# A change to a kernel

A Trainium2 kernel in raw Bass. Each change is traced through the code before it is run; then its result is given, and at the end why.

## The inputs

From the reference program:

~~~python
D_MODEL = 1024
BATCH = 1
SEQ = 128
DEPTH = 2
DEC_BATCH = 1
DEC_SEQ = 256
PAST_LEN = 128
GRID_W = 64
CHUNK = 128
Q_BLOCK = 128
SGU_GROUPS = 4
SGU_WIDTH = 256
MLA_HEADS = 4
MLA_Q_LORA = 256
MLA_KV_LORA = 128
MLA_NOPE = 64
MLA_ROPE = 32
MLA_V = 64
NA_HEADS = 4
NA_HEAD_DIM = 64
NA_WIN_ROWS = 8
NA_WIN_COLS = 16
DIFF_HEADS = 4
DIFF_QK_DIM = 64
DIFF_V_DIM = 2 * DIFF_QK_DIM
N_BRANCHES = 4
PEER_HEADS = 8
PEER_N_KEYS = 128
PEER_N_EXPERTS = PEER_N_KEYS * PEER_N_KEYS
PEER_KEY_DIM = 256
PEER_TOPK = 16
PEER_TOKEN_BLOCK = 128
ROPE_THETA = 10000.0
LN_EPS = 1e-6
NEG_BIG = -1e30
DEEPNORM_ALPHA = (2 * DEPTH) ** 0.25
DEEPNORM_BETA = (8 * DEPTH) ** -0.25
SPLITS = (SGU_WIDTH, SGU_WIDTH,
          MLA_Q_LORA, MLA_KV_LORA, MLA_ROPE,
          NA_HEADS * NA_HEAD_DIM, NA_HEADS * NA_HEAD_DIM, NA_HEADS * NA_HEAD_DIM,
          DIFF_HEADS * 2 * DIFF_QK_DIM, DIFF_HEADS * 2 * DIFF_QK_DIM, DIFF_HEADS * DIFF_V_DIM)
IN_WIDTH = sum(SPLITS)
~~~

The reference program's inputs, by name, type and shape:

~~~text
x_prompt: float32 [1, 128, 1024]
x_sample: float32 [1, 256, 1024]
cache_mla_ckv: float32 [1, 2, 128, 128]
cache_mla_krope: float32 [1, 2, 128, 32]
cache_na_k: float32 [1, 2, 128, 4, 64]
cache_na_v: float32 [1, 2, 128, 4, 64]
cache_diff_k: float32 [1, 2, 128, 4, 128]
cache_diff_v: float32 [1, 2, 128, 4, 128]
c: float32 [1, 1024]
c_ctx: float32 [1024]
w_mod: float32 [2, 1024, 6144]
b_mod: float32 [2, 6144]
w_in: float32 [2, 1024, 3232]
sgu_norm_g: float32 [2, 256]
sgu_w: float32 [2, 4, 128, 128]
sgu_b: float32 [2, 4, 128]
mla_q_norm_g: float32 [2, 256]
mla_w_uq: float32 [2, 256, 384]
mla_kv_norm_g: float32 [2, 128]
mla_w_ukv: float32 [2, 128, 512]
na_rpb: float32 [2, 4, 15, 31]
diff_lambda_q1: float32 [2, 64]
diff_lambda_k1: float32 [2, 64]
diff_lambda_q2: float32 [2, 64]
diff_lambda_k2: float32 [2, 64]
diff_norm_g: float32 [2, 128]
w_branch_a: float32 [2, 256, 1024]
w_branch_b: float32 [2, 256, 1024]
w_branch_c: float32 [2, 256, 1024]
w_branch_d: float32 [2, 512, 1024]
w_gate: float32 [2, 1024, 4096]
b_gate: float32 [2, 4096]
w_out: float32 [2, 1024, 1024]
ln1_g: float32 [2, 1024]
ln1_b: float32 [2, 1024]
peer_w_q: float32 [2, 1024, 2048]
peer_subkeys: float32 [2, 8, 2, 128, 128]
peer_u: float32 [2, 16384, 1024]
peer_v: float32 [2, 16384, 1024]
ln2_g: float32 [2, 1024]
ln2_b: float32 [2, 1024]
~~~

## The kernel

This version passes the check below. Parts that the changes do not touch are left out, as marked.

~~~python
from contextlib import ExitStack
import math
import numpy as np
import concourse.bass as bass
from concourse import mybir
F32 = mybir.dt.float32
I32 = mybir.dt.int32
U32 = mybir.dt.uint32
ALU = mybir.AluOpType
ACT = mybir.ActivationFunctionType
AX = mybir.AxisListType
P = 128
D = 1024
KD = D // P
DEPTH = 2
NT = 3
GRID_W = 64
EPS = 1e-6
ALPHA = (2 * DEPTH) ** 0.25
HEADS = 4
NOPE, ROPE, MV = 64, 32, 64
MQK = NOPE + ROPE
NA_D = 64
DQK, DV = 64, 128
PH, TOPK, NKEYS = 8, 16, 128
NEXP = NKEYS * NKEYS
KSEL = PH * TOPK
NEG_BIG = -1e30
LOWEST = -3.0e38
IN_W = 3232
AU, AV, CQ, CKV, KR, NQ, NK, NV, DQ, DK, DVO = 0, 256, 512, 768, 896, 928, 1184, 1440, 1696, 2208, 2720
C_CKV, C_KR, C_NK, C_NV, C_DK, C_DV, C_W = 0, 128, 160, 416, 672, 1184, 1696
OUT_A, OUT_B, OUT_C, OUT_D = 0, 256, 512, 768
R_SG, R_KVG, R_DG, R_LAM, R_L1G, R_W = 0, 256, 384, 512, 768, 2816
C_BM, C_BG, C_SB, C_QG, C_LI, C_LO, C_L2, COLS = 0, 48, 80, 84, 86, 88, 89, 105
K_ID, K_MA, K_IO, K_C16, K_S16, K_C32, K_S32, K_EPS, K_ON, K_W = 0, 128, 384, 400, 432, 464, 528, 592, 593, 594
W_SLOT = 1024
W_RING = 6
TT_FIRST = [0, 3, 7, 11]
B_NQ, B_NK, B_DQ, B_DK, TT_BLOCKS = 3, 5, 7, 11, 15
TT_SRC = [[CQ, CQ + 128, CKV], [NQ, NQ + 128, NK, NK + 128],
          [DQ + 128 * i for i in range(4)], [DK + 128 * i for i in range(4)]]
TT_CACHE = {0: [(2, C_CKV)], 1: [(2, C_NK), (3, C_NK + 128)], 3: [(i, C_DK + 128 * i) for i in range(4)]}
BRANCH_K = [2, 2, 2, 4]
HEAD_LAG = 2
P_BUFS = 6
SMALL_UQ, SMALL_KV = 0, 1
S_UKV, S_SW = 0, 512
STAGES = [(0, (0,)), (0, (1, 2)), (1, (0,)), (1, (1, 2))]
LATENT, CONTEXT = (1, 3), (0, 2)
EXPERT_TILES = [(0, 0), (0, 1), (0, 2), (1, 0), (1, 1), (1, 2)]
TILE_NO = {lt: n for n, lt in enumerate(EXPERT_TILES)}
TILES = len(EXPERT_TILES)
ALL_EXPERTS = KSEL * TILES
SMALL = 8
TIGHT = (0, 3)
def pair(n):
    return 2 if n in TIGHT else 1
STEP_EXPERTS = [tuple(range(KSEL * n + k, KSEL * n + k + pair(n))) for n in range(TILES) for k in range(0, KSEL, pair(n))]
ALL_STEPS = len(STEP_EXPERTS)
STEP_OF = {e: g for g, es in enumerate(STEP_EXPERTS) for e in es}
FIRST_STEP = [STEP_OF[KSEL * n] for n in range(TILES)] + [ALL_STEPS]
def done_at(tight, packed):
    out = []
    for g, es in enumerate(STEP_EXPERTS):
        n = es[0] // KSEL
        at = g + (tight if n in TIGHT else packed)
        out.append(max(at, out[-1] + (g == FIRST_STEP[n])) if out else at)
    return out
GELU_AT, WTS_AT, DIAG_AT, SUM_AT = done_at(1, 1), done_at(2, 1), done_at(3, 2), done_at(4, 2)
PLACES = SUM_AT[-1] + 1
def steps_at(when):
    out = [[] for _ in range(PLACES)]
    for p, g in enumerate(when):
        out[g].append(p)
    return out
GELU_IN, WTS_IN, DIAG_IN, SUM_IN = steps_at(GELU_AT), steps_at(WTS_AT), steps_at(DIAG_AT), steps_at(SUM_AT)
V_LAG = 6
U_SMALL, V_SMALL = 4, 7
RINGS = U_SMALL + V_SMALL
MORE = 5
PACKED = RINGS // 2 + MORE
MORE_AT = 13184
def row_slots():
    slot, use, before, uses, last = {}, {}, {}, {}, {}
    for n in range(TILES):
        for k in range(KSEL):
            e = KSEL * n + k
            if n in TIGHT:
                takes = [("u", e, k % U_SMALL, (k % U_SMALL,)), ("v", e, U_SMALL + k % V_SMALL, (U_SMALL + k % V_SMALL,))]
            else:
                takes = [("uv", e, RINGS + k % PACKED, (2 * (k % PACKED), 2 * (k % PACKED) + 1))]
            for what, e, at, cells in takes:
                key = (what, e)
                slot[key] = at
                uses[at] = use[key] = uses.get(at, 0) + 1
                before[key] = [x for i, x in enumerate(last.get(c) for c in cells) if x and x not in [last.get(c) for c in cells[:i]]]
                for c in cells:
                    last[c] = key
    return slot, use, before
ROW_SLOT, ROW_USE, ROW_BEFORE = row_slots()
def rows_of_dot(e):
    return ("u" if e // KSEL in TIGHT else "uv", e)
def rows_of_sum(e):
    return ("v" if e // KSEL in TIGHT else "uv", e)
M_BANKS = 6
HEAD_GROUPS = 4
HG = PH // HEAD_GROUPS
TOPK_PIECES = 15
BEST_PIECE = 11
def spread(ap, axis, n):
    shape = list(ap.shape)
    shape[axis] = n
    return ap.broadcast_to(shape)
def heads_of(m):
    return [(i, kind, h) for kind in "BCD" for i in range(len(STAGES[m][1])) for h in range(HEADS)]
def head_step(m, w):
    heads = heads_of(m)
    scores = [("s", m, w, n) for n in range(2 if heads[w][1] == "D" else 1)] if w < len(heads) else []
    pt = [("pt", m, w - HEAD_LAG)] if 0 <= w - HEAD_LAG < len(heads) else []
    o = [("o", m, w - HEAD_LAG - 1)] if w > HEAD_LAG else []
    return scores, pt + o
def branch_items(m, b):
    ot = [("ot", m, b, k) for k in range(BRANCH_K[b])]
    out = []
    for half in range(2):
        gates = [("gate", m, b, 4 * half + n) for n in range(4)]
        products = [("br", m, b, 4 * half + n) for n in range(4)]
        if half == 0:
            out += {0: ot, 3: gates + ot}.get(b, ot + gates) + products
        else:
            out += gates + products
    if b == 3:
        out[len(out) // 2:len(out) // 2] = [("ln1_rows", m)] + [("gb", m, q) for q in range(2)]
    return out
def gates_first(m):
    return [("gate", m, 0, n) for n in range(4)]
def middle_order(m):
    heads = heads_of(m)
    per = len(heads) // 3
    for w in range(len(heads) + HEAD_LAG + 1):
        p = min(w // per, 2)
        i = w - p * per
        scores, rest = head_step(m, w)
        if i == 0:
            wait = HEAD_LAG + 1 if p else 0
            steps = per if p < 2 else per + HEAD_LAG + 1
            late = [x for x in branch_items(m, p) if x not in gates_first(m)]
            share = [[] for _ in range(steps)]
            for n, x in enumerate(late):
                share[wait + n * (steps - wait) // len(late)].append(x)
        yield from scores
        yield from share[i]
        yield from rest
def mod_stage(l):
    return CONTEXT[l]
def modt(l, j):
    return ("modt", mod_stage(l), j, l)
def mod_by_vector(l, j):
    return l == 0 and j >= 4
def mod_items(l, parts):
    out, parts = [], list(parts)
    for n, j in enumerate(parts):
        if mod_by_vector(l, j):
            out += [("macc", mod_stage(l), j, k, l) for k in range(2)] + [modt(l, j)]
        else:
            out += [("mod", mod_stage(l), j, l)] + ([modt(l, parts[n - 1])] if n else [])
    return out if mod_by_vector(l, parts[-1]) else out + [modt(l, parts[-1])]
def stage_items(m):
    l, tiles = STAGES[m]
    T = len(tiles)
    blocks = T + (m in LATENT)
    out = [("begin", m)]
    if m in CONTEXT:
        out += mod_items(l, range(4))
    out += [("hT", m, i, q) for i in range(T) for q in range(2)]
    for j in range(7):
        out += [("proj", m, j, i) for i in range(T)]
        if m in CONTEXT:
            out += ([modt(l, 3 + j)] if j else [])
            if j < 6:
                out += [("macc", m, 4 + j, k, l) for k in range(2)] if mod_by_vector(l, 4 + j) else [("mod", m, 4 + j, l)]
    out += [("norms", m)] + gates_first(m)
    out += [("sgu", m, i) for i in range(T)]
    out += [("tt", m, i, g) for i in range(blocks) for g in range(4) if i < T or g in TT_CACHE]
    out += [("mq", m, i) for i in range(T)]
    out += [("kv", m, b) for b in range(blocks)]
    out += [("mqt", m, i) for i in range(T)]
    out += [("mkt", m, b) for b in range(blocks)]
    out += list(middle_order(m)) + [("outs", m)] + branch_items(m, 3)
    out += [("mix", m, j, i) for j in range(2) for i in range(T)]
    for i in range(T):
        out += [("ln1", m, i)] + [("h2T", m, i, q) for q in range(2)]
    out += [("h2", m, i, q) for i in range(T) for q in range(2)]
    for c in range(16):
        out.append(("pq", m, c))
        if m in CONTEXT and c == 3:
            out += mod_items(l, [10]) + mod_items(l, [11])
    out += [("ps", m, i, q) for i in range(T) for q in range(4)]
    out += [("topk", m, i, g, n) for i in range(T) for g in range(HEAD_GROUPS) for n in range(TOPK_PIECES)]
    return out
def work():
    stages = [stage_items(m) for m in range(len(STAGES))]
    latent = STAGES[1][1]
    def proj(j):
        return [("proj", 1, j, i) for i in range(len(latent))]
    begin = [("begin", 1)] + [("hT", 1, i, q) for i in range(len(latent)) for q in range(2)]
    early = begin + [x for j in range(7) for x in proj(j)] + gates_first(1)
    behind = {("proj", 0, 1, 0): begin, gates_first(0)[-1]: proj(0), ("outs", 0): proj(1), ("ln1", 0, 0): proj(2),
              ("ps", 0, 0, 3): proj(3)}
    first = stages[0].index(("topk", 0, 0, 1, 0))
    out, late = [], stages[0][first:]
    for x in stages[0][:first]:
        out += [x] + behind.get(x, [])
    rest = proj(4) + proj(5) + proj(6) + gates_first(1)
    step = -(-len(late) // len(rest))
    for n, x in enumerate(rest):
        out += [x] + late[step * n:step * (n + 1)]
    out += [x for x in stages[1] if x not in early] + stages[2] + stages[3]
    assert len(out) == len(set(out)) == sum(len(x) for x in stages)
    return out
WORK = work()
PLACE = {x: n for n, x in enumerate(WORK)}
def cost(x):
    T = len(STAGES[x[1]][1])
    return {"mod": 7, "modt": 1, "macc": 6, "hT": 1, "proj": 7, "norms": 12 * T, "gate": 1.8 * T, "sgu": 1, "tt": 1,
            "mq": 2, "kv": 1, "mqt": 1, "mkt": 1, "s": 1.5, "pt": 1, "o": 1, "ot": 1, "br": 0.6 * T, "outs": 8, "gb": 1.5,
            "mix": 7, "ln1": 9, "h2T": 2, "h2": 1, "pq": 1.8 * T, "ps": 1, "topk": 12 / HEAD_GROUPS}.get(x[0], 0)
def deal(first, last, steps):
    total = sum(cost(x) for x in WORK[first:last])
    out, done, n = [], 0.0, first
    for i in range(len(steps)):
        while n < last and done < total * (i + 1) / len(steps):
            done += cost(WORK[n])
            n += 1
        out.append(n)
    return out
def schedule():
    at = [0] * PLACES
    begin = [PLACE[("begin", m)] for m in range(4)] + [len(WORK)]
    spare, start = 24, 4
    for m in CONTEXT:
        n0 = TILE_NO[(STAGES[m][0], 0)]
        lo = FIRST_STEP[n0]
        body = range(lo + (start if m else 0), FIRST_STEP[n0 + 1])
        first = begin[m + 1] if m else PLACE[("topk", m, 0, 1, 3)]
        for n in range(lo, body.start):
            at[n] = begin[m + 1]
        for n, place in zip(body, deal(first, PLACE[("topk", m + 1, 0, 0, 0)], body)):
            at[n] = place
        first, last = PLACE[("topk", m + 1, 0, 1, 2)], begin[min(m + 3, 4)]
        body = range(FIRST_STEP[n0 + 1], FIRST_STEP[n0 + (3 if m == 0 else 2)] - spare)
        for n, place in zip(body, deal(first, last, body)):
            at[n] = place
        for n in range(body.stop, min(FIRST_STEP[n0 + 3] + start, PLACES)):
            at[n] = last
    assert at == sorted(at)
    return at
def finish_items(n):
    return [("fsum", n)] + [("fg", n, q) for q in range(2)] + [("fin", n)] + [("fl", n, q) for q in range(4)]
FINISH_AT = {SUM_AT[FIRST_STEP[n + 1] - 1]: n for n in range(TILES)}
def program():
    at, g, out = schedule(), 0, []
    for place in range(len(WORK) + 1):
        while g < len(at) and at[g] <= place:
            out.append(("step", g))
            if g in FINISH_AT:
                out += finish_items(FINISH_AT[g])
            g += 1
        out += WORK[place:place + 1]
    return out
PROGRAM = program()
LATENT_SHARE = {"proj": (1, 1), "mix": (1, 1), "pq": (1, 1), "gate": (1, 1), "br": (1, 1), "ps": (1, 1), "h2": (1, 1),
                "s": (2, 3), "pt": (2, 3), "o": (2, 3), "ot": (2, 3), "tt": (2, 3), "kv": (2, 3), "mqt": (2, 3), "mkt": (2, 3)}
def vector_sums():
    at, out = schedule(), []
    for e in range(ALL_EXPERTS):
        k, place = e % KSEL, at[SUM_AT[STEP_OF[e]]]
        x = WORK[place] if place < len(WORK) else ("end", -1)
        n, of = LATENT_SHARE.get(x[0], (0, 1)) if x[1] in LATENT else (0, 1) if x[0] in ("topk", "norms", "ln1") else (1, 4)
        out.append(SMALL <= k and (k + 1) * n // of > k * n // of)
    return out
VECTOR_SUM = vector_sums()
def by_vector(e):
    return VECTOR_SUM[e]
SUM_NO, _sums = [], {True: 0, False: 0}
for _e in range(ALL_EXPERTS):
    SUM_NO.append(_sums[by_vector(_e)])
    _sums[by_vector(_e)] += 1
def sums_before(e, vector):
    return sum(by_vector(i) == vector for i in range(e))
XN_NO, _made = {}, 0
for _x in WORK:
    if _x[0] == "begin":
        for _i in range(len(STAGES[_x[1]][1])):
            _made += 1
            XN_NO["hT", _x[1], _i] = _made
    elif _x[0] == "ln1":
        _made += 1
        XN_NO["h2T", _x[1], _x[2]] = _made
EXPERT_WORK = ("step", "fsum", "fg", "fin", "fl")
FIXED_BY = {"proj": "a", "gate": "a", "sgu": "v", "mq": "v", "kv": "a", "mqt": "v", "mkt": "a", "pt": "a", "ot": "a",
            "gb": "a", "o": "v", "br": "v", "mix": "v", "fg": "a", "fl": "v"}
def evacuator(x):
    kind = x[0]
    if kind in ("hT", "h2T", "h2", "ps"):
        return "av"[x[3] % 2]
    if kind == "pq":
        return "av"[x[2] % 2]
    if kind in ("mod", "modt"):
        return "a" if x[3] else "v"
    if kind == "tt":
        return "v" if x[3] == 0 else "a"
    if kind == "s":
        i, what, h = heads_of(x[1])[x[2]]
        return "v" if what == "C" and x[1] in LATENT else "p"
    return FIXED_BY[kind]
NO_PSUM = ("begin", "macc", "norms", "outs", "ln1_rows", "ln1", "topk", "step", "fsum", "fin")
ITEMS = [x for x in PROGRAM if x[0] not in NO_PSUM]
INDEX = {x: n for n, x in enumerate(ITEMS)}
EVAC_BY = [evacuator(x) for x in ITEMS]
EVAC_COUNT = []
_seen = {"v": 0, "a": 0, "p": 0}
for _w in EVAC_BY:
    _seen[_w] += 1
    EVAC_COUNT.append(_seen[_w])
ROWS = [x[1:] for x in WORK if x[0] == "s"]
ROW_NO = {x: n for n, x in enumerate(ROWS)}
LOCAL = {x: n - ROW_NO[(x[0], 0, 0)] for n, x in enumerate(ROWS)}
D_HEADS = [x for x in ROWS if heads_of(x[0])[x[1]][1] == "D" and x[2] == 0]
C_HEADS = [x for x in ROWS if heads_of(x[0])[x[1]][1] == "C" and x[0] in LATENT]
SLOTS = []
for _x in WORK:
    _m = _x[1]
    if _x[0] == "mod":
        SLOTS += [("mod", _m, _x[3], _x[2], q) for q in range(4)]
    elif _x[0] == "macc":
        SLOTS += [("mod", _m, _x[4], _x[2], 2 * _x[3] + q) for q in range(2)]
    elif _x[0] == "proj" and _x[3] == 0:
        SLOTS += [("in", _m, _x[2], q) for q in range(4)]
    elif _x[0] == "sgu" and _x[2] == 0:
        SLOTS += [("small", _m, SMALL_KV), ("small", _m, SMALL_UQ)]
    elif _x[0] == "gate":
        SLOTS += [("gate", _m, _x[2], _x[3])]
    elif _x[0] == "br" and _x[3] % 4 == 0:
        SLOTS += [("branch", _m, _x[2], _x[3] // 4, q) for q in range(BRANCH_K[_x[2]] // 2)]
    elif _x[0] == "mix" and _x[3] == 0:
        SLOTS += [("out", _m, _x[2], q) for q in range(4)]
    elif _x[0] == "pq":
        SLOTS += [("pq", _m, _x[2])]
    elif _x[0] == "ps" and _x[2:] == (0, 0):
        SLOTS += [("sub", _m, q) for q in range(2)]
SLOT_OF = {s: n for n, s in enumerate(SLOTS)}
HEAD_SLOTS = W_RING + RINGS * D // W_SLOT
HEAD_LAST = max(n for n, s in enumerate(SLOTS) if s[1] == 0)
W_PLACE, W_USE, W_BEFORE, _last = [], [], [], {}
for _n, _s in enumerate(SLOTS):
    _p = _n % (HEAD_SLOTS if _n <= HEAD_LAST else W_RING)
    W_PLACE.append(_p)
    W_USE.append(1 + W_PLACE[:-1].count(_p))
    W_BEFORE.append(_last.get(_p))
    _last[_p] = _n
PART_NO, _parts = {}, 0
for _s in SLOTS:
    if _s[0] in ("in", "out") or _s[0] == "mod" and not mod_by_vector(_s[2], _s[3]):
        if _s[-1] < 3:
            _parts += 1
            PART_NO[_s] = _parts
def last_item(s):
    m, T = s[1], len(STAGES[s[1]][1])
    if s[0] == "mod":
        return ("modt" if mod_by_vector(s[2], s[3]) else "mod", m, s[3], s[2])
    if s[0] == "in":
        return ("proj", m, s[2], T - 1)
    if s[0] == "small":
        return ("mq", m, T - 1) if s[2] == SMALL_UQ else ("kv", m, T - 1 + (m in LATENT))
    if s[0] == "gate":
        return s
    if s[0] == "branch":
        of = BRANCH_K[s[2]] // 2
        return ("br", m, s[2], 4 * s[3] + 4 // of * (s[4] + 1) - 1)
    if s[0] == "out":
        return ("mix", m, s[2], T - 1)
    if s[0] == "pq":
        return s
    return ("ps", m, T - 1, 2 * s[2] + 1)
PACK = ([("mod", j, q) for j in range(12) for q in range(4)] + [("in", j, q) for j in range(7) for q in range(4)]
        + [("small", q) for q in range(2)] + [("gate", b, n) for b in range(4) for n in range(8)]
        + [("branch", b, h, q) for b in range(4) for h in range(2) for q in range(BRANCH_K[b] // 2)]
        + [("out", j, q) for j in range(2) for q in range(4)] + [("pq", c) for c in range(16)] + [("sub", q) for q in range(2)])
PACK_OF = {s: n for n, s in enumerate(PACK)}
def slot_width(s):
    if s[0] == "small" and s[2] == SMALL_UQ:
        return 768
    if s[0] == "in":
        return 2 * min(512, IN_W - 512 * s[2])
    return W_SLOT
class Views:
    def __init__(self, work, words, T, base):
        latent = T == 2
        N, blocks = T * P, T + latent
        keys = blocks * P
        at = [base]
        def take(n):
            at[0] += n
            return at[0] - n
        def region(o, n):
            assert o + n <= words
            return work[:, o:o + n]
        self.T, self.N, self.blocks = T, N, blocks
        self.hT = region(take(KD * N), KD * N).rearrange("p (k n) -> p k n", k=KD)
        po = take(T * IN_W)
        self.proj = region(po, T * IN_W).rearrange("p (t n) -> p t n", t=T)
        to = take(TT_BLOCKS * keys)
        self.TT = region(to, TT_BLOCKS * keys).rearrange("p (b n) -> p b n", b=TT_BLOCKS)
        self.hold = region(to + B_DQ * keys, 2048 if latent else 256)
        self.VB = region(take(blocks * 256), blocks * 256).rearrange("p (b n) -> p b n", b=blocks)
        self.MQT = region(take(HEADS * N), HEADS * N).rearrange("p (h n) -> p h n", h=HEADS)
        self.MKT = region(take(HEADS * keys), HEADS * keys).rearrange("p (h n) -> p h n", h=HEADS)
        if latent:
            co = take(C_W)
            self.cache = region(co, C_W)
        mo = take(KD * N)
        self.merged = region(mo, KD * N).rearrange("p (k n) -> p k n", k=KD)
        self.MQ = region(mo, T * 384).rearrange("p (t n) -> p t n", t=T)
        self.KB = region(mo + T * 384, blocks * 384).rearrange("p (b h n) -> p b h n", b=blocks, h=HEADS)
        assert T * 384 + blocks * 384 <= KD * N
        so = take(4 * N)
        self.sg = region(so, 4 * N).rearrange("p (n q) -> p n q", n=4)
        if latent:
            outT = [to, to + 2 * N, to + B_NQ * keys, to + B_DQ * keys]
            assert 4 * N <= 3 * keys
            self.nbs = region(take(768), 768).rearrange("p (r n) -> p r n", r=2)
            self.turn = self.nbs.rearrange("p r n -> p (r n)")
            extra = take(2 * 384)
            self.PB = [self.proj[:, r // 2, DQ + 384 * (r % 2):DQ + 384 * (r % 2) + 384] for r in range(4)]
            self.PB += [region(extra + 384 * r, 384) for r in range(2)]
            self.PT = [region(co + o, 384).rearrange("p (b n) -> p b n", b=3) for o in (0, C_DK)]
            bo = take(2048)
            assert bo >= MORE_AT + 2 * MORE * D and to + T * D <= HEAD_BASE
            self.bias = region(bo, 2048).rearrange("p (t h n) -> p t h n", t=2, h=HEADS)
# ... lines 442 to 467 left out
M_WORDS = 25952
HEAD_BASE = 10560
def build(nc, a, outs):
    with ExitStack() as ctx:
        def sb(name, words, dt=F32):
            return ctx.enter_context(nc.sbuf_tensor(name, [P, words], dt))
        def sem(name):
            return ctx.enter_context(nc.semaphore(name))
# ... lines 476 to 486 left out
        bi = sb("bi", 256, U32)[:, :].rearrange("p (r n) -> p r n", r=2)
        gates = sb("gates", NT * KSEL)
        experts = sb("experts", NT * KSEL, I32)
        h2a = sb("h2a", D)
        acc = sb("acc", D)
# ... lines 492 to 494 left out
        wts = sb("wts", SMALL)
        ring = sb("ring", RINGS * D)
        psum = ctx.enter_context(nc.psum_tensor("psum", [P, 8, 512], F32))
        ident = consts[:, K_ID:K_ID + P]
        ones = consts[:, K_ON:K_ON + 1]
        VIEW = [Views(work, M_WORDS, len(tiles), 0 if m else HEAD_BASE) for m, (_, tiles) in enumerate(STAGES)]
        def pair_of_rows(key):
            c = 2 * (ROW_SLOT[key] - RINGS) * D
            return ring[:, c:c + 2 * D] if c + 2 * D <= RINGS * D else work[:, MORE_AT + c - 2 * (RINGS // 2) * D:MORE_AT + c - 2 * (RINGS // 2) * D + 2 * D]
        def row(what, e):
            if e // KSEL in TIGHT:
                c = ROW_SLOT[(what, e)] * D
                return ring[:, c:c + D]
            both = pair_of_rows(("uv", e))
            return both[:, 0:D] if what == "u" else both[:, D:2 * D]
        def weights(n, width):
            p = W_PLACE[n]
            if p < W_RING:
                return wring[:, p * W_SLOT:p * W_SLOT + width]
            return ring[:, (p - W_RING) * W_SLOT:(p - W_RING) * W_SLOT + width]
        def h2_of(t):
            return h2a[:, :] if t == 0 else VIEW[LATENT[0]].h2[:, t - 1, :]
# ... lines 517 to 529 left out
        best_ready, gate_exp, experts_ready = sem("best_ready"), sem("gate_exp"), sem("experts_ready")
        got = [sem(f"got{i}") for i in range(RINGS + PACKED)]
        dots_ready, gelu_ready, wts_ready, diags_made, rows_added, rows_acc = (
            sem(n) for n in ("dots_ready", "gelu_ready", "wts_ready", "diags_made", "rows_added", "rows_acc"))
        sums_ready, sums_free = sem("sums_ready"), sem("sums_free")
        def bank(name):
            return psum[:, INDEX[name] % M_BANKS, :]
        def full(eng, name):
            eng.wait_ge(psum_full, INDEX[name] + 1)
        def evacuated(eng, name):
            n = INDEX[name]
            eng.wait_ge({"v": dve_evac, "a": act_evac, "p": probs_ready}[EVAC_BY[n]], probs_count(name) if EVAC_BY[n] == "p" else EVAC_COUNT[n])
        def probs_count(name):
            return ROW_NO[name[1:]] + 1
        def all_evacuated(eng, names_):
            for who in "va":
                last = [n for n in names_ if EVAC_BY[INDEX[n]] == who]
                if last:
                    evacuated(eng, max(last, key=lambda n: INDEX[n]))
        def key_blocks(m):
            return list(range(VIEW[m].blocks))
        with nc.Block() as block:
# ... lines 552 to 579 left out
            def _(pe):
                pe.wait_ge(setup_loaded, 16 * 7)
                pe.wait_ge(silu_done, 1)
                def slot(s, k):
                    n = SLOT_OF[s]
                    pe.wait_ge(w_ready[W_PLACE[n]], 16 * W_USE[n])
                    return weights(n, slot_width(s)).rearrange("p (k n) -> p k n", k=k)
                def room(name):
                    if INDEX[name] >= M_BANKS:
                        evacuated(pe, ITEMS[INDEX[name] - M_BANKS])
                    return bank(name)
                def expert_step(g):
                    for e in [e for p in SUM_IN[g] for e in STEP_EXPERTS[p] if not by_vector(e)]:
                        if e % KSEL == 0 and e:
                            pe.wait_ge(sums_free, e // KSEL)
                        pe.wait_ge(got[ROW_SLOT[rows_of_sum(e)]], 16 * ROW_USE[rows_of_sum(e)])
                        pe.wait_ge(diags_made, SUM_NO[e] + 1)
                        for q in range(2):
                            last = nc.tensor.matmul(psum[:, 6 + q, :], wdiag[:, SUM_NO[e] % SMALL, :], row("v", e)[:, 512 * q:512 * (q + 1)],
                                                    start=(e % KSEL == 0), stop=False)
                        last.then_inc(rows_added, 1)
                def expert_work(it):
# ... lines 602 to 604 left out
                    elif kind == "fsum":
                        pe.wait_ge(rows_acc, sums_before(KSEL * (n + 1), True))
                        for q in range(2):
                            last = nc.tensor.matmul(psum[:, 6 + q, :], ident, acc[:, 512 * q:512 * (q + 1)], start=False, stop=True)
# ... lines 609 to 620 left out
                for it in PROGRAM:
# ... lines 622 to 627 left out
                    T, N = v.T, v.N
# ... lines 629 to 856 left out
            def _(act):
                act.wait_ge(setup_loaded, 16 * 7)
                nc.scalar.activation(silu, silu, ACT.Silu).then_inc(silu_done, 1)
                def taken(ins):
                    return ins.then_inc(act_evac, 1)
                sq, psq = [0], [0]
                def square_roots(width, scale):
                    sq[0] += 1
                    act.wait_ge(sq_in, sq[0])
                    nc.scalar.activation(stat[:, 16:16 + width], stat[:, 0:width], ACT.Sqrt,
                                         bias=consts[:, K_EPS:K_EPS + 1], scale=scale).then_inc(sq_out, 1)
                def expert_step(g):
                    for p in GELU_IN[g]:
                        es = STEP_EXPERTS[p]
                        act.wait_ge(dots_ready, es[-1] + 1)
                        s = es[0] % SMALL
                        nc.scalar.activation(acts[:, s:s + len(es)], dots[:, s:s + len(es)], ACT.Gelu).then_inc(gelu_ready, 1)
                    for p in DIAG_IN[g]:
                        act.wait_ge(wts_ready, p + 1)
                        for e in STEP_EXPERTS[p]:
                            if by_vector(e):
                                continue
# ... lines 879 to 897 left out
                def shift_scale(it, sh, sc):
                    kind, m, i, q = it
                    l, tiles = STAGES[m]
                    c = min(tiles[0], 1)
                    full(act, it)
                    evacuated(act, modt(l, 3 if kind == "hT" else 9))
                    for k in range(4):
                        n = 4 * q + k
                        last = nc.scalar.activation(VIEW[m].hT[:, n, i * P:(i + 1) * P], bank(it)[:, k * P:(k + 1) * P], ACT.Identity,
                                                    bias=modT[l][:, sh + n, c:c + 1], scale=modT[l][:, sc + n, c:c + 1])
                    taken(last)
                for it in PROGRAM:
# ... lines 910 to 915 left out
                    T, N = v.T, v.N
# ... lines 917 to 1037 left out
                    elif kind == "topk" and it[4] == BEST_PIECE:
                        t = tiles[it[2]]
                        act.wait_ge(best_ready, HEAD_GROUPS * TILE_NO[(l, t)] + it[3] + 1)
                        gt = gates[:, t * KSEL + it[3] * HG * TOPK:t * KSEL + (it[3] + 1) * HG * TOPK]
                        nc.scalar.activation(gt, gt, ACT.Exp).then_inc(gate_exp, 1)
            @block.vector
            def _(dve):
                dve.wait_ge(setup_loaded, 16 * 7)
                steps = [0]
                def step(ins):
                    steps[0] += 1
                    ins.then_inc(dve_step, 1)
                def sync():
                    dve.wait_ge(dve_step, steps[0])
                def link(ins):
                    step(ins)
                    sync()
                def taken(ins):
                    return ins.then_inc(dve_evac, 1)
                sq, psq = [0], [0]
                def roots(width):
                    sync()
                    sq[0] += 1
                    dve.sem_inc(sq_in, 1)
                    dve.wait_ge(sq_out, sq[0])
                    link(nc.vector.reciprocal(stat[:, 32:32 + width], stat[:, 16:16 + width]))
                bn = stat[:, 160:256]
                def mean_var(slot_, src, width):
                    nb = (width + 511) // 512
                    part = bn[:, 12 * (slot_ % 3):12 * (slot_ % 3) + 6 * nb]
                    for i in range(nb):
                        step(nc.vector.bn_stats(part[:, 6 * i:6 * i + 6], src[:, i * (width // nb):(i + 1) * (width // nb)]))
                    sync()
                    link(nc.vector.bn_aggr(bn[:, 36 + 2 * slot_:38 + 2 * slot_], part))
                    step(nc.vector.tensor_copy(stat[:, slot_:slot_ + 1], bn[:, 37 + 2 * slot_:38 + 2 * slot_]))
                def expert_step(g):
                    for e in [e for p in SUM_IN[g] for e in STEP_EXPERTS[p] if by_vector(e)]:
                        add_row(e)
                    if g < ALL_STEPS:
                        n = STEP_EXPERTS[g][0] // KSEL
                        l, t = EXPERT_TILES[n]
                        if g == FIRST_STEP[n]:
                            m = [n_ for n_, (l_, ts) in enumerate(STAGES) if l_ == l and t in ts][0]
                            evacuated(dve, ("h2", m, STAGES[m][1].index(t), 0))
                            evacuated(dve, ("h2", m, STAGES[m][1].index(t), 1))
                        for e in STEP_EXPERTS[g]:
                            u, key = row("u", e), rows_of_dot(e)
                            dve.wait_ge(got[ROW_SLOT[key]], 16 * ROW_USE[key])
                            nc.vector.tensor_tensor_reduce(u, u, h2_of(t), 1.0, 0.0, ALU.mult, ALU.add,
                                                           dots[:, e % SMALL:e % SMALL + 1]).then_inc(dots_ready, 1)
                    for p in WTS_IN[g]:
                        e, size = STEP_EXPERTS[p][0], len(STEP_EXPERTS[p])
                        s, tk = e % SMALL, EXPERT_TILES[e // KSEL][1] * KSEL + e % KSEL
                        dve.wait_ge(gelu_ready, p + 1)
                        if e >= SMALL:
# ... lines 1093 to 1096 left out
                def add_row(e):
                    n, w, v_row = e // KSEL, wts[:, e % SMALL:e % SMALL + 1], row("v", e)
                    dve.wait_ge(wts_ready, STEP_OF[e] + 1)
                    dve.wait_ge(got[ROW_SLOT[rows_of_sum(e)]], 16 * ROW_USE[rows_of_sum(e)])
                    if SUM_NO[e] == sums_before(KSEL * n, True):
                        if n:
                            dve.wait_ge(sums_ready, n)
                        ins = nc.vector.tensor_scalar(acc[:, :], v_row, w, None, ALU.mult)
                    else:
                        dve.wait_ge(rows_acc, SUM_NO[e])
                        ins = nc.vector.scalar_tensor_tensor(out=acc[:, :], in0=v_row, scalar=w, in1=acc[:, :], op0=ALU.mult, op1=ALU.add)
                    ins.then_inc(rows_acc, 1)
# ... lines 1109 to 1148 left out
                def normalised(m, i, k):
                    nc.vector.tensor_scalar(VIEW[m].xn[:, i, :], x[:, STAGES[m][1][i], :], bn[:, 36 + 2 * k:37 + 2 * k], stat[:, 32 + k:33 + k],
                                            ALU.subtract, ALU.mult).then_inc(xn_ready, 1)
                def shift_scale(it, sh, sc):
                    kind, m, i, q = it
                    l, tiles = STAGES[m]
                    c = min(tiles[0], 1)
                    full(dve, it)
                    evacuated(dve, modt(l, 3 if kind == "hT" else 9))
                    for k in range(4):
                        n = 4 + k
                        last = nc.vector.tensor_scalar(VIEW[m].hT[:, n, i * P:(i + 1) * P], bank(it)[:, k * P:(k + 1) * P],
                                                       modT[l][:, sc + n, c:c + 1], modT[l][:, sh + n, c:c + 1], ALU.mult, ALU.add)
                    taken(last)
# ... lines 1163 to 1183 left out
                def rotate(dst, src, t, groups, half, kc, ks, hold):
                    cs = spread(consts[:, kc + (t - 1) * half:kc + t * half].unsqueeze(1), 1, groups)
                    sn = spread(consts[:, ks + (t - 1) * half:ks + t * half].unsqueeze(1), 1, groups)
                    x1, x2 = src[:, :, 0:half], src[:, :, half:2 * half]
                    bufs = [hold[:, i * groups * half:(i + 1) * groups * half].rearrange("p (g n) -> p g n", g=groups) for i in range(4)]
                    for b_, (u, w) in zip(bufs, [(x1, cs), (x2, sn), (x2, cs), (x1, sn)]):
                        step(nc.vector.tensor_tensor(b_, u, w, ALU.mult))
                    sync()
                    step(nc.vector.tensor_tensor(dst[:, :, 0:half], bufs[0], bufs[1], ALU.subtract))
                    return nc.vector.tensor_tensor(dst[:, :, half:2 * half], bufs[2], bufs[3], ALU.add)
                def norms(m):
                    v, (l, tiles) = VIEW[m], STAGES[m]
                    T = v.T
# ... lines 1197 to 1244 left out
                def ln1(m, i):
                    v, (l, tiles) = VIEW[m], STAGES[m]
                    xt = x[:, tiles[i], :]
                    if i == 0:
                        dve.wait_ge(ln1_in, 16 * (m + 1))
                    mean_var(0, xt, D)
                    roots(1)
                    link(nc.vector.scalar_tensor_tensor(out=xt, in0=xt, scalar=bn[:, 36:37], in1=v.ln1[:, 0:D], op0=ALU.subtract, op1=ALU.mult))
                    link(nc.vector.scalar_tensor_tensor(out=xt, in0=xt, scalar=stat[:, 32:33], in1=v.ln1[:, D:2 * D], op0=ALU.mult, op1=ALU.add))
                    mean_var(0, xt, D)
                    roots(1)
                    normalised(m, i, 0)
# ... lines 1257 to 1276 left out
                def top_experts(m, i, g):
# ... lines 1278 to 1297 left out
                    yield
                    gt = gates[:, t * KSEL + n0:t * KSEL + n0 + HG * TOPK].rearrange("p (h k) -> p h k", h=HG)
                    bg = best[:, h0:h0 + HG, :]
                    nc.vector.tensor_tensor(gt, bg, spread(bg[:, :, 0:1], 2, TOPK), ALU.subtract).then_inc(best_ready, 1)
# ... lines 1302 to 1318 left out
                    link(nc.vector.tensor_scalar(selA, selA, cols[:, l, C_LO:C_LO + 1], None, ALU.add))
                    nc.vector.tensor_copy(experts[:, t * KSEL + n0:t * KSEL + n0 + HG * TOPK], selA).then_inc(experts_ready, 1)
                    dve.wait_ge(gate_exp, HEAD_GROUPS * TILE_NO[(l, t)] + g + 1)
                    link(nc.vector.tensor_reduce(stat[:, 0:HG], gt, AX.X, ALU.add))
# ... lines 1323 to 1333 left out
                for it in PROGRAM:
# ... lines 1335 to 1340 left out
                    T, N = v.T, v.N
# ... lines 1342 to 1512 left out
            def _(pool):
                pool.wait_ge(setup_loaded, 16 * 7)
                def ask(what, e):
                    key = (what, e)
                    for was, b in ROW_BEFORE[key]:
                        if was == "u":
                            pool.wait_ge(dots_ready, b + 1)
                        else:
                            pool.wait_ge(rows_acc if by_vector(b) else rows_added, SUM_NO[b] + 1)
                    at = EXPERT_TILES[e // KSEL][1] * KSEL + e % KSEL
                    index = bass.IndirectOffsetOnAxis(ap=experts[:, at:at + 1], axis=0)
                    if what == "uv":
                        dst, table = pair_of_rows(key), a["peer_uv"]
                    else:
                        dst, table = row(what, e), a["peer_" + what]
                    pool.indirect_dma_start(dst, None, table, index).then_inc(got[ROW_SLOT[key]], 16)
                for n in range(TILES):
                    for k in range(KSEL):
                        e = KSEL * n + k
                        if k % (HG * TOPK) == 0:
                            pool.wait_ge(experts_ready, e // (HG * TOPK) + 1)
                        if n not in TIGHT:
                            ask("uv", e)
                            continue
                        ask("u", e)
                        if k >= V_LAG:
                            ask("v", e - V_LAG)
                    if n in TIGHT:
                        for e in range(KSEL * (n + 1) - V_LAG, KSEL * (n + 1)):
                            ask("v", e)
_OUTS = [(1, 128, 1024), (1, 256, 1024), (2, 128, 128), (2, 128, 32), (2, 128, 256), (2, 128, 256), (2, 128, 512), (2, 128, 512)]
_SHAPES = [(1, 128, 1024), (1, 256, 1024), (1, 2, 128, 128), (1, 2, 128, 32), (1, 2, 128, 4, 64), (1, 2, 128, 4, 64),
           (1, 2, 128, 4, 128), (1, 2, 128, 4, 128)]
def shape_constants():
# ... lines 1547 to 1552 left out
    c[:, K_MA:K_MA + 256] = np.tile(np.where(inside, 0.0, NEG_BIG), (2, 4))
# ... lines 1554 to 1567 left out
    def put(key, block):
        pack[:, PACK_OF[key], :, 0:block.shape[-1]] = block
    def rows_of(w, col, width, k0, nk):
        block = w[:, k0 * P:(k0 + nk) * P, col:col + width].reshape(DEPTH, nk, P, width)
        return block.transpose(0, 2, 1, 3).reshape(DEPTH, P, nk * width)
# ... lines 1573 to 1617 left out
def kernel(**inputs):
    import concourse.bacc as _bacc
    from concourse.bass_utils import run_bass_kernel_spmd as _run
    nc = _bacc.Bacc("TRN2", target_bir_lowering=False, num_devices=1)
    arrays = {f"in_{n}": w for n, w in layouts({k: np.asarray(w) for k, w in inputs.items()}).items()}
    a = {n[3:]: nc.dram_tensor(n, w.shape, F32, kind="ExternalInput").ap() for n, w in arrays.items()}
    outs = [nc.dram_tensor(f"out_{i}", s, F32, kind="ExternalOutput").ap() for i, s in enumerate(_OUTS)]
    build(nc, a, outs)
    r = _run(nc, [arrays], core_ids=[0])
    return tuple(r.results[0][f"out_{i}"].reshape(s) for i, s in enumerate(_SHAPES))
~~~

## The check

Each version is built for the chip and then run in the instruction-level simulator with its race detector on. The run must end, and the outputs must be finite and agree with the reference within bounds. A version can fail by a data race, a semaphore race, a deadlock, NaN or inf, wrong values, a read of memory that it has not written, or a refusal by the build. The simulator fills memory that was never written with NaN and refuses most reads of bytes that still belong to an earlier tile.

## Change 1, to the kernel above

~~~diff
--- before.py
+++ after.py
@@ -54,9 +54,8 @@
 ALL_EXPERTS = KSEL * TILES
 SMALL = 8
 TIGHT = (0, 3)
-def pair(n):
-    return 2 if n in TIGHT else 1
-STEP_EXPERTS = [tuple(range(KSEL * n + k, KSEL * n + k + pair(n))) for n in range(TILES) for k in range(0, KSEL, pair(n))]
+PAIR = 2
+STEP_EXPERTS = [tuple(range(e, e + PAIR)) for e in range(0, ALL_EXPERTS, PAIR)]
 ALL_STEPS = len(STEP_EXPERTS)
 STEP_OF = {e: g for g, es in enumerate(STEP_EXPERTS) for e in es}
 FIRST_STEP = [STEP_OF[KSEL * n] for n in range(TILES)] + [ALL_STEPS]
@@ -89,7 +88,8 @@
             if n in TIGHT:
                 takes = [("u", e, k % U_SMALL, (k % U_SMALL,)), ("v", e, U_SMALL + k % V_SMALL, (U_SMALL + k % V_SMALL,))]
             else:
-                takes = [("uv", e, RINGS + k % PACKED, (2 * (k % PACKED), 2 * (k % PACKED) + 1))]
+                c = 2 * ((k + RINGS // 2) % PACKED)
+                takes = [("uv", e, RINGS + c // 2, (c, c + 1) if c < RINGS - 1 else (c + 1, c + 2))]
             for what, e, at, cells in takes:
                 key = (what, e)
                 slot[key] = at
@@ -238,7 +238,7 @@
 def schedule():
     at = [0] * PLACES
     begin = [PLACE[("begin", m)] for m in range(4)] + [len(WORK)]
-    spare, start = 24, 4
+    spare, start = 12, 4
     for m in CONTEXT:
         n0 = TILE_NO[(STAGES[m][0], 0)]
         lo = FIRST_STEP[n0]
~~~

### Trace

1. Hunks, in order.
   - `PAIR = 2` makes every step two experts. `ALL_STEPS` becomes 384 and `FIRST_STEP` = 0, 64, 128, 192, 256, 320, 384. This touches the `dots`, `acts` and `wts` columns, `wdiag` and all expert counters.
   - Packed rows now start at pair 5, in `work`. Their cells are 0..9 for the ring and 11..20 for `work`.
   - `spare` goes from 24 to 12 steps.

2. Do cells match addresses? k=0 gives c=10, slot 16 and cells (11,12). `pair_of_rows` has 10D+2D > 11D, so it takes `work[13184:15232]`. k=4 gives c=18 and cells (19,20), ending at 13184+10240=23424, the bound in the assert on `bo`. k=5 gives c=0, slot 11, ring rows 0,1, cells (0,1). k=9 gives ring rows 8,9. Among the expert rows, ring row 10 is used only by tight v rows and keeps its own cell. No overlap of expert rows escapes `ROW_BEFORE`.

3. Lags. Tile 0 ends with step 63: gelu 64, wts 65, diag 66, sum 67. Step 64 in `done_at`: gelu 65, wts max(65,66)=66, diag 67, sum 68. Step 65: wts 66, diag 67, sum 68. Step 66: 67, 68, 68.

4. Can tight to packed deadlock? v of e=127 waits for the sum of 120 (step 60, place 64); DVE and PE do sums at 64 before the dots. Pairs k=0..4 then have no predecessor. k=5 waits for the dots of 124 and 125, k=6 for those of 126 and 127. k=7 has cells 4,5, last held by v 126 and 127, summed at 67; its dot is at step 67. In `expert_step` on DVE the `SUM_IN` loop comes first, and PE's sum at 67 needs diag 66 and wts 65 only. k=8 and k=9 need sums up to 124 (place 66). k=10 waits for k=0's sum at 68, and its dot is at 69. The order is satisfiable with no slack to spare at k=7.

5. Middle: k waits for k-10, five steps back, whose sum lies three places earlier. Packed to packed at 128: k=0 needs 120 of the old tile (sum 126), and k=7 needs 127 (sum 129, dot 131). Packed to tight at 192: u0 and u1 need 125 (sum 192), u2 and u3 need 126 (sum 193, dots 193, sum first). For that sum, ACT at 193 first does the gelu of step 192, whose dots precede. v0 needs 127 (sum 193) and is summed at 196. No cycle.

6. Are eight small columns enough? `wts` of step 64 at 66 replaces step 60 (sum 64); step 67's at 68 replaces step 63 (sum 67). `dots` of step 64 replace step 60, whose gelu DVE awaited at 62. `wdiag` written at 67 for step 65 replaces at latest step 61, summed at 65. The waits after `if e >= SMALL:` and around the diagonal are partly left out; their exact form cannot be read, though size-2 steps already pass through them in tight tiles.

7. Is `work` now overwritten too early? Pair 5 previously came after the sums at 67; now k=0 needs `experts_ready` 5 and the sum at 64. Step 64 is placed after `("topk", 1, 0, 1, 2)`. DVE is then past its evacuation of `("ps", 1, 1, 3)`, so PE has finished reading the projection inputs; the Trainium skill's PSUM page says matmuls start and complete in program order. Scores and temporaries needed by `topk` of i=1 outlive the earlier point as well, so they cannot lie in that window. The definition of `h2` is left out. Nothing printed is newly exposed.

8. Schedule. The body for tiles 1 and 2 is 128-12=116 steps against 232 single ones, so experts advance at the same rate or later: expert 160 is dotted at 17/116 against 33/232. Top-k groups and their normalised gates stay ahead. Steps 180..195 sit at `begin[3]`; tile 2's last sum is at 193, before stage 3 reuses `work`. `PLACES` is 386; the last range is min(388,386), so every entry is filled and sorted.

9. Counters: gelu and wts count steps on both sides, and `dots_ready` waits `es[-1] + 1`. `got[slot]` has one DMA in flight, because reuse waits for the sum. PE's first sum of tile 1 at 68 follows `fsum` after step 67, by the +1 in `done_at`.

10. Weighing: the riskiest new access is the early gather of tile 1's k=0 into `work`, closed by `pool.wait_ge(experts_ready, ...)` with the wait on expert 120's sum; a tight order is k=7 at step 67, closed by sums standing before dots. Left-out waits keep some doubt. The forecast is a pass.

Verdict before the run: it passes the check (chance of passing: 85 in 100).

### Result

The version passed the check. It also gave the right result on a Trainium2 chip.

## Why change 1 passed

A near version deadlocked:

~~~text
DeadlockException: Deadlock detected!
simulate(): machine quiescent with 18 timeline(s) still parked — deadlock:
  Core 0: ACT waits for DVE, DVE waits for PL, PL waits for PE, PE waits for ACT.
  Core 0: ACT is stuck at I-9782 (Activation, kernel.py:872): dots_ready (Sem172) is 130 and must be >= 132. DVE I-25938 (ISA, kernel.py:1085) would add 1, but comes 1 instruction after I-15404, where DVE is stuck; 637 more instructions would add to it.
[cut]
~~~

From that version to this one:

~~~diff
--- before.py
+++ after.py
@@ -89,5 +89,6 @@
                 takes = [("u", e, k % U_SMALL, (k % U_SMALL,)), ("v", e, U_SMALL + k % V_SMALL, (U_SMALL + k % V_SMALL,))]
             else:
-                takes = [("uv", e, RINGS + k % PACKED, (2 * (k % PACKED), 2 * (k % PACKED) + 1))]
+                c = 2 * ((k + RINGS // 2) % PACKED)
+                takes = [("uv", e, RINGS + c // 2, (c, c + 1) if c < RINGS - 1 else (c + 1, c + 2))]
             for what, e, at, cells in takes:
                 key = (what, e)
~~~

The risk is the handover from tile 0 to tile 1. The last tight experts, 126 and 127, form step 63. Its diagonals fall at place 66 and its PE sums at 67. At place 66, ACT's `expert_step` runs `GELU_IN` first, which holds step 65: `act.wait_ge(dots_ready, es[-1] + 1)` asks for 132.

The near version gave k=2 (expert 130, step 65) cells 4 and 5, last held by the v rows of 126 and 127. Pool therefore waits on `rows_added`, PE on `diags_made`, ACT on dots 130 and 131, and DVE on the gather of 130. The message shows this ring, with `dots_ready` at 130 against 132. DVE is stuck one instruction before the dot that would add to `dots_ready`; the code has the `got` wait there, and at 130 that is the wait of expert 130.

The line `c = 2 * ((k + RINGS // 2) % PACKED)` keeps it right. Experts 128 to 132 go to `work`, cells 11 to 20, without tight predecessors, and cells 4 and 5 come only at k=7, step 67. Dots 130 and 131 then depend on no late sum, so ACT reaches the diagonals of step 63 and PE's sum frees the row.

The rule comes from the code: a gather needed by a dot must not wait for a sum whose diagonals ACT issues behind a gelu of that same dot. The message confirms it.

The trace in hindsight. The forecast was right. Step 4 decided it, but only partly by the true cause. Its "needs diag 66 and wts 65 only" is false: ACT reaches that diagonal after the gelu of step 65, so `dots_ready` 132 is needed too. "no slack to spare at k=7" is false: the message has Pool waiting for PE, and a dot at step 66 would still work, one step of slack. Step 10's "closed by sums standing before dots" is false for the same reason: the freeing sum is PE's, and step 65's independent dots close it. Step 9's "because reuse waits for the sum" is false for tight u slots, which wait on `dots_ready`. Steps 6 and 7 rested on left-out lines; the pass settles their doubts for these runs.

To carry over. When a change alters how many experts a step holds or which ring cells rows reuse, trace the first gathers after each tile boundary through every engine's issue order, including the gelu that ACT must pass before the diagonal that frees the old row.
